# A change to a kernel

A Trainium2 kernel in Tile. Each change is traced through the code before it is run; then its result is given, and at the end why.

## The reference

~~~python
import jax, jax.numpy as jnp
from jax import lax
import numpy as np
D_MODEL = 1024
BATCH = 1
SEQ = 1024
DEPTH = 2
N_A = DEPTH // 2
N_B = DEPTH - N_A
CHUNK = 64
LEFT_CHUNKS = 8
BAND = (LEFT_CHUNKS + 1) * CHUNK
PAD = LEFT_CHUNKS * CHUNK
D_RNN = D_MODEL
LRU_BLOCKS = 8
LRU_BW = D_RNN // LRU_BLOCKS
CONV_W = 4
LRU_C = 8.0
N_HEADS = 16
HEAD_DIM = D_MODEL // N_HEADS
MAX_REL = 2 * CHUNK
MIN_REL = -(CHUNK - 1)
NREL = MAX_REL - MIN_REL + 1
D_FF = 4 * D_MODEL
EPS = 1e-6
kernel_name = 'yoco_rglru_chunk_relbias_hybrid'
def rmsnorm(x, g):
    xf = x.astype(jnp.float32)
    y = xf * lax.rsqrt(jnp.mean(xf * xf, axis=-1, keepdims=True) + EPS)
    return (y * g.astype(jnp.float32)).astype(x.dtype)
def causal_depthwise_conv(x, w, b):
    s = x.shape[1]
    xp = jnp.pad(x, ((0, 0), (CONV_W - 1, 0), (0, 0)))
    out = b + xp[:, 0:s] * w[0]
    for k in range(1, CONV_W):
        out = out + xp[:, k:k + s] * w[k]
    return out
def rg_lru(x, w_gate, b_gate, lam):
    bsz, s, _ = x.shape
    xf = x.astype(jnp.float32)
    xb = xf.reshape(bsz, s, LRU_BLOCKS, LRU_BW)
    g = jnp.einsum('bsnd,nde->bsne', xb, w_gate.astype(jnp.float32)) + b_gate.astype(jnp.float32)
    r = jax.nn.sigmoid(g[..., :LRU_BW]).reshape(bsz, s, D_RNN)
    i = jax.nn.sigmoid(g[..., LRU_BW:]).reshape(bsz, s, D_RNN)
    log_a = -LRU_C * r * jax.nn.softplus(-lam.astype(jnp.float32))
    a = jnp.exp(log_a)
    b = jnp.sqrt(-jnp.expm1(2.0 * log_a)) * (i * xf)
    def combine(left, right):
        a1, b1 = left
        a2, b2 = right
        return a1 * a2, a2 * b1 + b2
    _, h = lax.associative_scan(combine, (a, b), axis=1)
    return h.astype(x.dtype)
def recurrent_block(x, w_in, conv_w, conv_b, w_gate, b_gate, lam, w_out):
    u = x @ w_in
    gate, rec = u[..., :D_RNN], u[..., D_RNN:]
    rec = causal_depthwise_conv(rec, conv_w, conv_b)
    h = rg_lru(rec, w_gate, b_gate, lam)
    return (jax.nn.gelu(gate) * h) @ w_out
def shared_kv(x, kv_norm, w_kv, k_norm):
    bsz, s, _ = x.shape
    h = rmsnorm(x, kv_norm)
    kv = (h @ w_kv).reshape(bsz, s, 2, N_HEADS, HEAD_DIM)
    k = rmsnorm(kv[:, :, 0], k_norm)
    v = kv[:, :, 1]
    k = jnp.pad(k.transpose(0, 2, 1, 3), ((0, 0), (0, 0), (PAD, 0), (0, 0)))
    v = jnp.pad(v.transpose(0, 2, 1, 3), ((0, 0), (0, 0), (PAD, 0), (0, 0)))
    return k, v
def chunk_band_attention(q, k_pad, v_pad, rel_bias):
    bsz, s = q.shape[:2]
    nc = s // CHUNK
    qc = q.reshape(bsz, nc, CHUNK, N_HEADS, HEAD_DIM).transpose(1, 0, 3, 2, 4)
    qi = jnp.arange(CHUNK)[:, None]
    kj = jnp.arange(BAND)[None, :]
    dist = qi + PAD - kj
    idx = jnp.clip(dist, MIN_REL, MAX_REL) - MIN_REL
    bias = rel_bias.astype(jnp.float32)[:, idx]
    scale = HEAD_DIM ** -0.5
    def one_chunk(args):
        c, qb = args
        kb = lax.dynamic_slice_in_dim(k_pad, c * CHUNK, BAND, axis=2)
        vb = lax.dynamic_slice_in_dim(v_pad, c * CHUNK, BAND, axis=2)
        sc = jnp.einsum('bhqd,bhkd->bhqk', qb, kb).astype(jnp.float32) * scale + bias
        valid = (c * CHUNK - PAD + jnp.arange(BAND)) >= 0
        sc = jnp.where(valid, sc, -jnp.inf)
        p = jax.nn.softmax(sc, axis=-1).astype(vb.dtype)
        return jnp.einsum('bhqk,bhkd->bhqd', p, vb)
    o = lax.map(one_chunk, (jnp.arange(nc), qc))
    return o.transpose(1, 0, 3, 2, 4).reshape(bsz, s, N_HEADS * HEAD_DIM)
def sqrelu_mlp(x, w_up, w_down):
    return jnp.square(jax.nn.relu(x @ w_up)) @ w_down
def setup_inputs(seed: int = 0) -> dict:
    key = jax.random.key(seed)
    ks = jax.random.split(key, 24)
    f32 = jnp.float32
    def nrm(k, shape, fan_in):
        return jax.random.normal(k, shape, f32) * (fan_in ** -0.5)
    def gain(k, shape):
        return 1.0 + 0.05 * jax.random.normal(k, shape, f32)
    x = jax.random.normal(ks[0], (BATCH, SEQ, D_MODEL), f32)
    a_norm = gain(ks[1], (N_A, D_MODEL))
    a_w_in = nrm(ks[2], (N_A, D_MODEL, 2 * D_RNN), D_MODEL)
    a_conv_w = nrm(ks[3], (N_A, CONV_W, D_RNN), CONV_W)
    a_conv_b = 0.01 * jax.random.normal(ks[4], (N_A, D_RNN), f32)
    a_w_gate = nrm(ks[5], (N_A, LRU_BLOCKS, LRU_BW, 2 * LRU_BW), LRU_BW)
    a_b_gate = 0.01 * jax.random.normal(ks[6], (N_A, LRU_BLOCKS, 2 * LRU_BW), f32)
    u = jax.random.uniform(ks[7], (N_A, D_RNN), f32, 0.9, 0.999)
    base = u ** (1.0 / LRU_C)
    a_lambda = jnp.log(base) - jnp.log1p(-base)
    a_w_out = nrm(ks[8], (N_A, D_RNN, D_MODEL), D_RNN)
    kv_norm = gain(ks[9], (D_MODEL,))
    w_kv = nrm(ks[10], (D_MODEL, 2 * N_HEADS * HEAD_DIM), D_MODEL)
    k_norm = gain(ks[11], (HEAD_DIM,))
    b_norm = gain(ks[12], (N_B, D_MODEL))
    b_w_q = nrm(ks[13], (N_B, D_MODEL, N_HEADS * HEAD_DIM), D_MODEL)
    b_q_norm = gain(ks[14], (N_B, HEAD_DIM))
    b_rel_bias = 0.1 * jax.random.normal(ks[15], (N_B, N_HEADS, NREL), f32)
    b_w_o = nrm(ks[16], (N_B, N_HEADS * HEAD_DIM, D_MODEL), N_HEADS * HEAD_DIM)
    mlp_norm = gain(ks[17], (DEPTH, D_MODEL))
    w_up = nrm(ks[18], (DEPTH, D_MODEL, D_FF), D_MODEL)
    w_down = nrm(ks[19], (DEPTH, D_FF, D_MODEL), D_FF)
    return {'x': x, 'a_norm': a_norm, 'a_w_in': a_w_in, 'a_conv_w': a_conv_w,
            'a_conv_b': a_conv_b, 'a_w_gate': a_w_gate, 'a_b_gate': a_b_gate,
            'a_lambda': a_lambda, 'a_w_out': a_w_out, 'kv_norm': kv_norm, 'w_kv': w_kv,
            'k_norm': k_norm, 'b_norm': b_norm, 'b_w_q': b_w_q, 'b_q_norm': b_q_norm,
            'b_rel_bias': b_rel_bias, 'b_w_o': b_w_o, 'mlp_norm': mlp_norm,
            'w_up': w_up, 'w_down': w_down}
def reference(x, a_norm, a_w_in, a_conv_w, a_conv_b, a_w_gate, a_b_gate, a_lambda,
              a_w_out, kv_norm, w_kv, k_norm, b_norm, b_w_q, b_q_norm, b_rel_bias,
              b_w_o, mlp_norm, w_up, w_down):
    bsz, s, _ = x.shape
    h = x
    k_pad = None
    v_pad = None
    for l in range(DEPTH):
        if l < N_A:
            h = h + recurrent_block(rmsnorm(h, a_norm[l]), a_w_in[l], a_conv_w[l], a_conv_b[l],
                                    a_w_gate[l], a_b_gate[l], a_lambda[l], a_w_out[l])
        else:
            if l == N_A:
                k_pad, v_pad = shared_kv(h, kv_norm, w_kv, k_norm)
            j = l - N_A
            q = (rmsnorm(h, b_norm[j]) @ b_w_q[j]).reshape(bsz, s, N_HEADS, HEAD_DIM)
            q = rmsnorm(q, b_q_norm[j])
            o = chunk_band_attention(q, k_pad, v_pad, b_rel_bias[j])
            h = h + o @ b_w_o[j]
        h = h + sqrelu_mlp(rmsnorm(h, mlp_norm[l]), w_up[l], w_down[l])
    return h
_drawn_inputs = setup_inputs
def setup_inputs(seed=0):
    import zlib
    import numpy as np
    out = dict(_drawn_inputs(seed))
    spreads = {}
    factors = {'a_b_gate': 8.0,
     'kv_norm': 5.237,
     'k_norm': 8.0,
     'b_norm': 8.0,
     'b_q_norm': 8.0,
     'b_rel_bias': 8.0}
    for name, (base, spread) in spreads.items():
        noise = np.random.default_rng([zlib.crc32(name.encode()), seed]).standard_normal(out[name].shape)
        drawn = base * np.exp(spread * noise) if base else spread * noise
        out[name] = __import__('jax').numpy.asarray(drawn.astype(out[name].dtype))
    for name, factor in factors.items():
        out[name] = (out[name] * factor).astype(out[name].dtype)
    return out
~~~

## The kernel

This version passes the check below. Lines that stand in the diff are not repeated here, as marked.

~~~python
from contextlib import ExitStack
import concourse.bass as bass
import concourse.tile as tile
from concourse import mybir
from concourse._compat import with_exitstack
from concourse.masks import make_identity
F32 = mybir.dt.float32
F32R = mybir.dt.float32r
AF = mybir.ActivationFunctionType
ALU = mybir.AluOpType
P = 128
T = 1024
D = 1024
NF = 8
H2 = 512
# ... lines 16 to 22 stand in the diff
NVEC = 13
@with_exitstack
def tile_yoco_rglru_chunk_attention(
    ctx: ExitStack,
    tc: tile.TileContext,
    xT: bass.AP,
    w_in: bass.AP,
    w_gate: bass.AP,
    w_out: bass.AP,
    w_kv: bass.AP,
    w_q: bass.AP,
    w_o: bass.AP,
    w_up: bass.AP,
    w_down: bass.AP,
    vecs: bass.AP,
    hnorm: bass.AP,
    relb: bass.AP,
    outT: bass.AP,
):
    nc = tc.nc
# ... lines 43 to 55 stand in the diff
    def gf(s="g"):
# ... lines 57 to 72 stand in the diff
    pool.memset(eps, EPS)
    bdiag = cp.tile([P, P], F32R, name="bdiag")
    pool.memset(bdiag.bitcast(F32), 0.0)
    pool.memset(bdiag.bitcast(F32)[0:64, 0:64], 1.0)
# ... lines 77 to 87 stand in the diff
            pool.tensor_tensor(raw, raw, gain.unsqueeze(2).broadcast_to([P, NF, P]), ALU.mult)
# ... lines 89 to 100 stand in the diff
            pe.matmul(ps, lhsT=wl[:, k0 + k, :], rhs=xh, start=False, stop=k == n - 1)
    def split(src, gain=None):
        h = gr("h")
        l = gr("l")
        if gain is None:
            act.activation(h, src, AF.Copy)
            dve.tensor_tensor(l, src, h.bitcast(F32), ALU.subtract)
        else:
# ... lines 109 to 130 stand in the diff
            r = gf("rneg")
            act.activation(r, s, AF.Ln, scale=1.0 / D, bias=eps)
# ... lines 133 to 149 stand in the diff
    sp8 = cp.tile([P, NF], F32, name="sp8")
    e0 = cp.tile([P, NF], F32, name="e0")
    e1 = cp.tile([P, NF], F32, name="e1")
    e2 = cp.tile([P, NF], F32, name="e2")
    dve.tensor_scalar(e0, lam, -1.0, None, ALU.mult)
    dve.tensor_tensor(e1, e0, lam, ALU.max)
    act.activation(e1, e1, AF.Exp, scale=-1.0)
    dve.tensor_scalar(e2, e1, 2.0, None, ALU.add)
    dve.reciprocal(e2, e2)
    dve.tensor_tensor(e1, e1, e2, ALU.mult)
    dve.tensor_tensor(e2, e1, e1, ALU.mult)
    dve.tensor_scalar(sps, e2, 1.0 / 19, 1.0 / 17, ALU.mult, ALU.add)
    for m in (15, 13, 11, 9, 7, 5, 3, 1):
        dve.tensor_tensor(sps, sps, e2, ALU.mult)
        dve.tensor_scalar(sps, sps, 1.0 / m, None, ALU.add)
    dve.scalar_tensor_tensor(sps, sps, 2.0, e1, ALU.mult, ALU.mult)
    dve.scalar_tensor_tensor(sps, e0, 0.0, sps, ALU.max, ALU.add)
# ... lines 167 to 184 stand in the diff
            act.activation(
                ct, rec[h][:, 0:H2], AF.Identity,
                scale=vec[:, V_CW, n : n + 1], bias=vec[:, V_CB, n : n + 1],
            )
            for k in range(1, 4):
                dve.scalar_tensor_tensor(
                    ct, rec[h][:, k : k + H2], vec[:, V_CW + k, n : n + 1], ct, ALU.mult, ALU.add
                )
# ... lines 193 to 221 stand in the diff
            dve.scalar_tensor_tensor(q, q, 4.0, r[h], ALU.subtract, ALU.mult)
# ... lines 223 to 302 stand in the diff
                order += [(j, h) for h in range(2) for j in range(4, 8)]
            else:
                order = [(j, h) for j in range(NF) for h in range(2)]
# ... lines 306 to 500 stand in the diff
def _layout(inp):
    import numpy as np
    f = {k: np.asarray(v) for k, v in inp.items()}
    def blocks(w):
        nb = w.shape[1] // P
        return w.reshape(NF, P, nb, P).transpose(2, 1, 0, 3)
    a = {}
    a["xT"] = f["x"][0].T.reshape(NF, P, T)
    a["w_in"] = blocks(f["a_w_in"][0])
    a["w_gate"] = f["a_w_gate"][0].transpose(1, 0, 2)
    a["w_out"] = blocks(f["a_w_out"][0])
    a["w_kv"] = blocks(f["w_kv"])
    a["w_q"] = blocks(f["b_w_q"][0])
    a["w_o"] = blocks(f["b_w_o"][0])
    a["w_up"] = np.stack([blocks(f["w_up"][l]) for l in range(2)])
    a["w_down"] = np.stack(
        [
            f["w_down"][l].reshape(8, 4, P, 4, 2, P).transpose(0, 3, 2, 4, 1, 5).reshape(32, P, NF, P)
            for l in range(2)
        ]
    )
    rows = [f["a_norm"][0]] + [f["a_conv_w"][0][k] for k in range(4)] + [f["a_conv_b"][0]]
    rows += [f["a_b_gate"][0][:, :P].reshape(-1), f["a_b_gate"][0][:, P:].reshape(-1), f["a_lambda"][0]]
    rows += [f["kv_norm"], f["b_norm"][0], f["mlp_norm"][0], f["mlp_norm"][1]]
    a["vecs"] = np.stack([r.reshape(NF, P) for r in rows]).transpose(2, 0, 1)
    a["hnorm"] = np.stack([np.concatenate([g, g]) for g in (f["b_q_norm"][0], f["k_norm"])], axis=1)
    dist = np.arange(P)[:, None] + 512 - np.arange(640)[None, :]
    a["relb"] = f["b_rel_bias"][0][:, np.clip(dist, -63, 128) + 63]
    return {k: np.ascontiguousarray(a[k]) for k in _NAMES}
def kernel(**inputs):
    import numpy as np
    import concourse.bacc as bacc
    from concourse.bass_utils import run_bass_kernel_spmd
    nc = bacc.Bacc("TRN2", target_bir_lowering=False, num_devices=1)
    lay = _layout(inputs)
    arrays, args = {}, []
    for name in _NAMES:
        a = lay[name]
        arrays[f"in_{name}"] = a
        args.append(
            nc.dram_tensor(f"in_{name}", a.shape, mybir.dt.from_np(a.dtype), kind="ExternalInput").ap()
        )
    args.append(nc.dram_tensor("out_0", (NF, P, T), F32, kind="ExternalOutput").ap())
    with tile.TileContext(nc) as tc:
        tile_yoco_rglru_chunk_attention(tc, *args)
    r = run_bass_kernel_spmd(nc, [arrays], core_ids=[0])
    got = r.results[0]["out_0"]
    return np.ascontiguousarray(got.reshape(D, T).T).reshape(1, T, D)
~~~

## The check

Each version is built for the chip and then run in the instruction-level simulator with its race detector on. The run must end, and the outputs must be finite and agree with the reference within bounds. A version can fail by a data race, a semaphore race, a deadlock, NaN or inf, wrong values, a read of memory that it has not written, or a refusal by the build. The simulator fills memory that was never written with NaN and refuses most reads of bytes that still belong to an earlier tile. Tile gives a tile its slot at its first write; tiles of one tag take their slots in the order in which the code first writes them, while other ready work may be reordered; a deadlock over slots is found when the kernel is built.

## Change 1, to the kernel above

~~~diff
--- before.py
+++ after.py
@@ -16,7 +16,10 @@
 NH = 16
 HD = 64
 EPS = 1e-6
-NG = 66
+NG = 74
+NS = 7
+LAG = 3
+JP = 4
 NCHUNK = 8
 MASK = 1e30
 V_AN, V_CW, V_CB, V_BR, V_BI, V_LAM, V_KVN, V_BN, V_MN = 0, 1, 5, 6, 7, 8, 9, 10, 11
@@ -43,13 +46,14 @@
     act, dve, pool, pe = nc.scalar, nc.vector, nc.gpsimd, nc.tensor
     cp = ctx.enter_context(tc.tile_pool(name="cp", bufs=1))
     gp = ctx.enter_context(tc.tile_pool(name="gp", bufs=NG))
-    sp = ctx.enter_context(tc.tile_pool(name="sp", bufs=8))
+    sp = ctx.enter_context(tc.tile_pool(name="sp", bufs=NS))
     wp = ctx.enter_context(tc.tile_pool(name="wp", bufs=3))
-    tp = ctx.enter_context(tc.tile_pool(name="tp", bufs=8))
-    ps1 = ctx.enter_context(tc.tile_pool(name="ps1", bufs=4, space=bass.MemoryType.PSUM))
+    tp = ctx.enter_context(tc.tile_pool(name="tp", bufs=12))
+    ps1 = ctx.enter_context(tc.tile_pool(name="ps1", bufs=1, space=bass.MemoryType.PSUM))
     ps2 = ctx.enter_context(tc.tile_pool(name="ps2", bufs=2, space=bass.MemoryType.PSUM))
     dp = ctx.enter_context(tc.tile_pool(name="dp", bufs=1, space=bass.MemoryType.DRAM))
     cnt = [0]
+    ring = [0]
     def nm(s):
         cnt[0] += 1
         return f"{s}_{cnt[0]}"
@@ -57,16 +61,19 @@
         return gp.tile([P, H2], F32, tag="g", name=nm(s))
     def gr(s="r"):
         return gp.tile([P, H2], F32R, tag="g", name=nm(s))
-    def sf(w=640):
-        return sp.tile([P, w], F32, tag="s", name=nm("s"))
+    def sf(w=H2, s="s"):
+        return sp.tile([P, w], F32, tag="s", name=nm(s))
     def tiny():
         return tp.tile([P, 1], F32, tag="t", name=nm("t"))
-    def bank():
-        return ps1.tile([P, H2], F32, tag="ps", name=nm("ps"))
+    def bank(tag=None):
+        if tag is None:
+            tag = ("pj", "tp", "po", "tp")[ring[0] % 4]
+            ring[0] += 1
+        return ps1.tile([P, H2], F32, tag=tag, name=nm(tag), bufs=2 if tag == "tp" else 1)
+    def hs(h):
+        return slice(h * H2, (h + 1) * H2)
     vec = cp.tile([P, NVEC, NF], F32, name="vec")
-    act.dma_start(vec, vecs)
     hn = cp.tile([P, 2], F32, name="hn")
-    act.dma_start(hn, hnorm)
     ones = cp.tile([P, P], F32, name="ones")
     pool.memset(ones, 1.0)
     eps = cp.tile([P, 1], F32, name="eps")
@@ -77,11 +84,34 @@
     pool.memset(bdiag.bitcast(F32)[64:128, 64:128], 1.0)
     ident = cp.tile([P, P], F32, name="ident")
     make_identity(nc, ident)
-    gq = cp.tile([P, 1], F32, name="gq")
-    dve.tensor_scalar(gq, hn[:, 0:1], 0.125, None, ALU.mult)
-    gk = cp.tile([P, 1], F32, name="gk")
-    dve.tensor_scalar(gk, hn[:, 1:2], -1.0, None, ALU.mult)
-    def load_w(src, gain=None):
+    g_kv, g_q = vec[:, V_KVN, :], vec[:, V_BN, :]
+    wlist = [(w_in[NF], None, pool)]
+    for n in range(1, NF):
+        wlist.append((w_in[NF + n], None, pool))
+        if n >= LAG:
+            wlist.append((w_in[n - LAG], None, pool))
+    wlist += [(w_in[n], None, pool) for n in range(NF - LAG, NF)]
+    wlist += [(w_out[j], None, dve) for j in range(NF)]
+    def mlp_weights(layer):
+        for c in range(NCHUNK):
+            for m in range(4):
+                wlist.append((w_up[layer, c * 4 + m], None, dve))
+            for m in range(4):
+                wlist.append((w_down[layer, c * 4 + m], None, dve))
+    mlp_weights(0)
+    for t in range(NF):
+        wlist += [(w_q[t], g_q, dve), (w_kv[t], g_kv, dve), (w_kv[NF + t], g_kv, dve)]
+    wlist += [(w_o[j], None, dve) for j in range(JP)]
+    wlist.append((w_o[:, :, NF - 1, :].rearrange("j p m -> p j m"), None, dve))
+    wlist += [(w_o[j], None, dve) for j in range(JP, NF)]
+    mlp_weights(1)
+    ready = []
+    fetched = [0]
+    def fetch():
+        if fetched[0] == len(wlist):
+            return
+        src, gain, eng = wlist[fetched[0]]
+        fetched[0] += 1
         raw = wp.tile([P, NF, P], F32, tag="raw", name=nm("raw"), bufs=2)
         nc.sync.dma_start(raw, src)
         if gain is not None:
@@ -89,12 +119,16 @@
         wh = wp.tile([P, NF, P], F32R, tag="wh", name=nm("wh"))
         act.activation(wh, raw, AF.Copy)
         wl = wp.tile([P, NF, P], F32R, tag="wl", name=nm("wl"))
-        dve.tensor_tensor(wl, raw, wh.bitcast(F32), ALU.subtract)
-        return wh, wl
-    def mm3(ps, w, k0, xs, half):
+        eng.tensor_tensor(wl, raw, wh.bitcast(F32), ALU.subtract)
+        ready.append((wh, wl))
+    def next_w():
+        while len(ready) < 2 and fetched[0] < len(wlist):
+            fetch()
+        return ready.pop(0)
+    def mm3(ps, w, k0, xs, half, span=None):
         wh, wl = w
         n = len(xs)
-        for k in range(n):
+        for k in range(n) if span is None else span:
             xh, xl = xs[k][half]
             pe.matmul(ps, lhsT=wh[:, k0 + k, :], rhs=xh, start=k == 0, stop=False)
             pe.matmul(ps, lhsT=wh[:, k0 + k, :], rhs=xl, start=False, stop=False)
@@ -109,22 +143,24 @@
             act.activation(h, src, AF.Copy, scale=gain)
             dve.scalar_tensor_tensor(l, src, gain, h.bitcast(F32), ALU.mult, ALU.subtract)
         return h, l
+    def lnexp():
+        tc.keep_in_program_order(act.preload_act_table_set("natural_log_exp_and_others"))
     def newton(r, ssum, n):
-        t = sf(H2)
+        t = sf()
         dve.scalar_tensor_tensor(t, r, 0.5 / n, r, ALU.mult, ALU.mult)
         dve.scalar_tensor_tensor(t, ssum, n * EPS, t, ALU.add, ALU.mult)
         dve.scalar_tensor_tensor(r, t, 1.5, r, ALU.subtract, ALU.mult)
     class Norm:
         def __init__(self):
             self.acc = [None, None]
-        def add(self, half, x):
+        def add(self, half, x, eng=dve):
             if self.acc[half] is None:
                 self.acc[half] = gf("acc")
                 act.activation(self.acc[half], x, AF.Square)
             else:
-                q = sf(H2)
+                q = sf()
                 act.activation(q, x, AF.Square)
-                dve.tensor_tensor(self.acc[half], self.acc[half], q, ALU.add)
+                eng.tensor_tensor(self.acc[half], self.acc[half], q, ALU.add)
         def rneg(self, half):
             s = bank()
             pe.matmul(s, lhsT=ones, rhs=self.acc[half], start=True, stop=True)
@@ -133,17 +169,30 @@
             act.activation(r, r, AF.Exp, scale=-0.5)
             newton(r, s, D)
             return r
-    def hs(h):
-        return slice(h * H2, (h + 1) * H2)
+    lnexp()
     n1 = Norm()
     X = [[None, None] for _ in range(NF)]
+    xin = [[None, None] for _ in range(NF)]
     for h in range(2):
         for k in range(NF):
             xt = gf("x")
-            act.dma_start(xt, xT[k, :, hs(h)])
+            nc.sync.dma_start(xt, xT[k, :, hs(h)])
+            xin[k][h] = xt
+            if h == 0 and k == 0:
+                nc.sync.dma_start(vec, vecs)
+                fetch()
+            if h == 0 and k == 5:
+                nc.sync.dma_start(hn, hnorm)
             X[k][h] = split(xt, vec[:, V_AN, k : k + 1])
-            n1.add(h, xt)
-    R = [n1.rneg(h) for h in range(2)]
+    R = []
+    for h in range(2):
+        for k in range(NF):
+            n1.add(h, xin[k][h], pool if h else dve)
+        R.append(n1.rneg(h))
+    gq = cp.tile([P, 1], F32, name="gq")
+    gk = cp.tile([P, 1], F32, name="gk")
+    dve.tensor_scalar(gq, hn[:, 0:1], 0.125, None, ALU.mult)
+    dve.tensor_scalar(gk, hn[:, 1:2], -1.0, None, ALU.mult)
     lam = vec[:, V_LAM, :]
     sps = cp.tile([P, NF], F32, name="sps")
     sp4 = cp.tile([P, NF], F32, name="sp4")
@@ -167,18 +216,26 @@
     dve.tensor_scalar(sp4, sps, 4.0, None, ALU.mult)
     dve.tensor_scalar(sp8, sps, -8.0, None, ALU.mult)
     def rec_proj(n):
-        w = load_w(w_in[NF + n])
+        w = next_w()
         rec = []
         for h in range(2):
             ps = bank()
             mm3(ps, w, 0, X, h)
-            rt = gp.tile([P, H2 + 3], F32, tag="g", name=nm("rec"))
+            rt = sf(H2 + 3, "rec")
             if h == 0:
                 dve.memset(rt[:, 0:3], 0.0)
             else:
                 dve.tensor_copy(rt[:, 0:3], rec[0][:, H2 : H2 + 3])
             dve.scalar_tensor_tensor(rt[:, 3:], ps, -1.0, R[h], ALU.mult, ALU.mult)
             rec.append(rt)
+        graw = wp.tile([P, 2, P], F32, tag="graw", name=nm("graw"), bufs=1)
+        nc.sync.dma_start(graw, w_gate[:, n, :].rearrange("p (a b) -> p a b", a=2))
+        gh = wp.tile([P, 2, P], F32R, tag="gh", name=nm("gh"), bufs=2)
+        act.activation(gh, graw, AF.Copy)
+        gl = wp.tile([P, 2, P], F32R, tag="gl", name=nm("gl"), bufs=2)
+        pool.tensor_tensor(gl, graw, gh.bitcast(F32), ALU.subtract)
+        return rec, (gh, gl)
+    def conv(n, rec):
         c, cs = [], []
         for h in range(2):
             ct = gf("c")
@@ -193,29 +250,27 @@
             c.append(ct)
             cs.append(split(ct))
         return c, cs
-    def lru(n, c, cs):
-        graw = wp.tile([P, 2, P], F32, tag="graw", name=nm("graw"), bufs=2)
-        nc.sync.dma_start(graw, w_gate[:, n, :].rearrange("p (a b) -> p a b", a=2))
-        gh = wp.tile([P, 2, P], F32R, tag="gh", name=nm("gh"), bufs=2)
-        act.activation(gh, graw, AF.Copy)
-        gl = wp.tile([P, 2, P], F32R, tag="gl", name=nm("gl"), bufs=2)
-        dve.tensor_tensor(gl, graw, gh.bitcast(F32), ALU.subtract)
-        r, i, t, u = [], [], [], []
-        for h in range(2):
-            for e, dst, vb in ((0, r, V_BR), (1, i, V_BI)):
-                ps = bank()
-                mm3(ps, (gh, gl), e, [cs], h)
+    def gates(n, gw, c, cs):
+        r, i, t = [], [], []
+        for e, dst, vb in ((0, r, V_BR), (1, i, V_BI)):
+            ps = ps2.tile([P, 2 * H2], F32, tag="sc", name=nm("sc"))
+            for h in range(2):
+                mm3(ps[:, hs(h)], gw, e, [cs], h)
+            for h in range(2):
                 s = gf("sig")
-                act.activation(s, ps, AF.Sigmoid, bias=vec[:, vb, n : n + 1])
+                act.activation(s, ps[:, hs(h)], AF.Sigmoid, bias=vec[:, vb, n : n + 1])
                 dst.append(s)
         for h in range(2):
             tt = gf("tanh")
             act.activation(tt, r[h], AF.Tanh, scale=sp4[:, n : n + 1])
             t.append(tt)
+            pool.tensor_tensor(i[h], i[h], c[h], ALU.mult)
         for h in range(2):
             act.activation(r[h], r[h], AF.Exp, scale=sp8[:, n : n + 1])
-        for h in range(2):
-            pool.tensor_tensor(i[h], i[h], c[h], ALU.mult)
+        return r, i, t
+    def lru(r, i, t):
+        u, hh = [], []
+        for h in range(2):
             q = gf("q")
             dve.tensor_scalar(r[h], r[h], 1.0, None, ALU.add)
             dve.scalar_tensor_tensor(q, t[h], 1.0, r[h], ALU.add, ALU.mult)
@@ -223,80 +278,90 @@
             u.append(q)
         for h in range(2):
             act.activation(t[h], t[h], AF.Sqrt, scale=0.25)
-        hh = []
         for h in range(2):
             dve.tensor_scalar(r[h], u[h], -0.5, -1.0, ALU.mult, ALU.add)
             dve.scalar_tensor_tensor(t[h], t[h], -1.0, u[h], ALU.mult, ALU.mult)
-            dve.tensor_tensor(t[h], t[h], i[h], ALU.mult)
-            ht = gf("hs")
+            pool.tensor_tensor(t[h], t[h], i[h], ALU.mult)
+            ht = u[h]
             dve.tensor_tensor_scan(
                 ht, r[h], t[h], 0.0 if h == 0 else hh[0][:, H2 - 1 : H2], ALU.mult, ALU.add
             )
             hh.append(ht)
         return hh
-    HS = [None] * NF
-    prev = None
-    for n in range(NF):
-        cur = rec_proj(n)
-        if prev is not None:
-            HS[n - 1] = lru(n - 1, *prev)
-        prev = cur
-    Y = [[None, None] for _ in range(NF)]
-    for n in range(NF):
-        w = load_w(w_in[n])
+    def gelu_gate(n):
+        w = next_w()
         for h in range(2):
             ps = bank()
             mm3(ps, w, 0, X, h)
-            g = sf(H2)
+            g = sf()
             dve.scalar_tensor_tensor(g, ps, -1.0, R[h], ALU.mult, ALU.mult)
             act.activation(g, g, AF.Gelu_apprx_tanh)
-            if n == 0 and h == 0:
-                HS[NF - 1] = lru(NF - 1, *prev)
             dve.tensor_tensor(g, g, HS[n][h], ALU.mult)
             Y[n][h] = split(g)
-    def out_order():
-        full = [(j, h) for j in range(NF - 3) for h in range(2)]
-        return full + [(j, h) for h in range(2) for j in range(NF - 3, NF)]
-    def close(x, j, h, norm, gain):
-        norm.add(h, x)
-        return split(x, gain)
-    def proj_out(w_dram, Z, resid, mg):
-        norm = Norm()
-        XR = [[None, None] for _ in range(NF)]
-        XS = [[None, None] for _ in range(NF)]
-        rr = [None, None]
-        ws = {}
-        for j, h in out_order():
-            if j not in ws:
-                ws[j] = load_w(w_dram[j])
-            xo = sf(H2)
-            act.dma_start(xo, resid[j, :, hs(h)])
-            ps = bank()
-            mm3(ps, ws[j], 0, Z, h)
+    HS = [None] * NF
+    Y = [[None, None] for _ in range(NF)]
+    prev = None
+    for n in range(NF + 1):
+        if n < NF:
+            rec, gw = rec_proj(n)
+        if prev is not None:
+            rit = gates(n - 1, *prev)
+        if n < NF:
+            prev = (gw, *conv(n, rec))
+        if n > 0:
+            HS[n - 1] = lru(*rit)
+        if LAG <= n < NF:
+            gelu_gate(n - LAG)
+    for n in range(NF - LAG, NF):
+        gelu_gate(n)
+    def out_order(j0):
+        full = [(j, h) for j in range(j0, NF - 2) for h in range(2)]
+        return full + [(j, h) for h in range(2) for j in range(NF - 2, NF)]
+    class Out:
+        def __init__(self, resid, mg):
+            self.resid, self.mg = resid, mg
+            self.norm = Norm()
+            self.XR = [[None, None] for _ in range(NF)]
+            self.XS = [[None, None] for _ in range(NF)]
+            self.rr = [None, None]
+        def first(self, ps, j, h):
+            xo = sf()
+            nc.sync.dma_start(xo, self.resid[j, :, hs(h)])
             xt = gf("xr")
             dve.tensor_tensor(xt, ps, xo, ALU.add)
-            XR[j][h] = xt
-            XS[j][h] = close(xt, j, h, norm, vec[:, V_MN + mg, j : j + 1])
+            self.XR[j][h] = xt
+        def last(self, j, h):
+            xt = self.XR[j][h]
+            self.norm.add(h, xt)
+            g = None if self.mg is None else vec[:, V_MN + self.mg, j : j + 1]
+            self.XS[j][h] = split(xt, g)
             if j == NF - 1:
-                rr[h] = norm.rneg(h)
-        return XR, XS, rr
-    def mlp(layer, XR, XS, rr, done):
+                self.rr[h] = self.norm.rneg(h)
+        def whole(self, Z, j0):
+            ws = {}
+            for j, h in out_order(j0):
+                if j not in ws:
+                    ws[j] = next_w()
+                ps = bank()
+                mm3(ps, ws[j], 0, Z, h)
+                self.first(ps, j, h)
+                self.last(j, h)
+    def mlp(o, done):
         for c in range(NCHUNK):
             HID = [[None, None] for _ in range(4)]
             for mp in range(2):
-                ws = [load_w(w_up[layer, c * 4 + 2 * mp + m]) for m in range(2)]
+                ws = [next_w() for m in range(2)]
                 for h, m in ((0, 0), (0, 1), (1, 0), (1, 1)):
                     ps = bank()
-                    mm3(ps, ws[m], 0, XS, h)
-                    m = 2 * mp + m
-                    z = sf(H2)
-                    dve.scalar_tensor_tensor(z, ps, 0.0, rr[h], ALU.max, ALU.mult)
+                    mm3(ps, ws[m], 0, o.XS, h)
+                    z = sf()
+                    dve.scalar_tensor_tensor(z, ps, 0.0, o.rr[h], ALU.max, ALU.mult)
                     hh = gr("hid")
                     act.activation(hh, z, AF.Square)
                     pool.tensor_tensor(z, z, z, ALU.mult)
                     hl = gr("hid")
                     dve.tensor_tensor(hl, z, hh.bitcast(F32), ALU.subtract)
-                    HID[m][h] = (hh, hl)
+                    HID[2 * mp + m][h] = (hh, hl)
             last = c == NCHUNK - 1
             if last:
                 order = [(j, h) for jp in range(2) for h in range(2) for j in (2 * jp, 2 * jp + 1)]
@@ -306,195 +371,256 @@
             ws = {}
             for j, h in order:
                 if j // 2 not in ws:
-                    ws[j // 2] = load_w(w_down[layer, c * 4 + j // 2])
+                    ws[j // 2] = next_w()
                 ps = bank()
                 mm3(ps, ws[j // 2], (j % 2) * 4, HID, h)
-                x = XR[j][h]
+                x = o.XR[j][h]
                 dve.tensor_tensor(x, ps, x, ALU.add)
                 if last:
                     done(j, h, x)
-    XR, XS, rr = proj_out(w_out, Y, xT, 0)
+    lnexp()
+    o1 = Out(xT, 0)
+    o1.whole(Y, 0)
     x2d = dp.tile([NF, P, T], F32, name="x2d")
     od = dp.tile([NF, P, T], F32, name="od")
-    n2 = Norm()
-    X = [[None, None] for _ in range(NF)]
-    R = [None, None]
+    o2 = Out(None, None)
     def done1(j, h, x):
-        act.dma_start(x2d[j, :, hs(h)], x)
-        X[j][h] = close(x, j, h, n2, None)
-        if j == NF - 1:
-            R[h] = n2.rneg(h)
-    mlp(0, XR, XS, rr, done1)
-    g_kv, g_q = vec[:, V_KVN, :], vec[:, V_BN, :]
-    def head_norm(w, h, gain):
-        ps = bank()
-        mm3(ps, w, 0, X, h)
-        q = gf("q")
-        dve.scalar_tensor_tensor(q, ps, -1.0, R[h], ALU.mult, ALU.mult)
-        sh = gr("sh")
-        act.activation(sh, q, AF.Square)
-        s = sf(H2)
-        pool.tensor_tensor(s, q, q, ALU.mult)
-        sl = gr("sl")
-        dve.tensor_tensor(sl, s, sh.bitcast(F32), ALU.subtract)
-        ss = bank()
-        pe.matmul(ss, lhsT=bdiag, rhs=sh, start=True, stop=False)
-        pe.matmul(ss, lhsT=bdiag, rhs=sl, start=False, stop=True)
-        r = gf("hr")
-        act.activation(r, ss, AF.Ln, scale=1.0 / HD, bias=eps)
-        act.activation(r, r, AF.Exp, scale=-0.5)
-        newton(r, ss, HD)
-        dve.scalar_tensor_tensor(q, q, gain, r, ALU.mult, ALU.mult)
-        return q
+        nc.sync.dma_start(x2d[j, :, hs(h)], x)
+        o2.XR[j][h] = x
+        o2.last(j, h)
+    mlp(o1, done1)
+    X, R = o2.XS, o2.rr
     EV, OD = slice(0, 64), slice(64, 128)
-    def project(t):
-        Q = [[None, None], [None, None]]
-        K = [[None, None], [None, None]]
-        KL = [None, None]
-        VS = [None, None]
-        w = load_w(w_q[t], g_q)
-        for h in range(2):
-            q = head_norm(w, h, gq)
-            for e, (mine, other) in enumerate(((EV, OD), (OD, EV))):
-                st = gr("qs")
+    SIDES = ((EV, OD), (OD, EV))
+    class Proj:
+        def __init__(self, t):
+            self.t = t
+            self.Q = [[None, None], [None, None]]
+            self.K = [[None, None], [None, None]]
+            self.KL = [None, None]
+            self.VS = [None, None]
+        def normed(self, q, sh, sl, gain):
+            ss = bank("tp")
+            pe.matmul(ss, lhsT=bdiag, rhs=sh, start=True, stop=False)
+            pe.matmul(ss, lhsT=bdiag, rhs=sl, start=False, stop=True)
+            r = gf("hr")
+            act.activation(r, ss, AF.Ln, scale=1.0 / HD, bias=eps)
+            act.activation(r, r, AF.Exp, scale=-0.5)
+            newton(r, ss, HD)
+            dve.scalar_tensor_tensor(q, q, gain, r, ALU.mult, ALU.mult)
+        def post(self, kind, h, q, sh, sl):
+            if kind == 2:
+                pt = bank("tp")
+                for b in range(4):
+                    pe.transpose(pt[:, b * P : (b + 1) * P], q[:, b * P : (b + 1) * P], ident)
+                pv = pt.rearrange("p (b f) -> p b f", b=4)
+                vs = []
+                for e in range(2):
+                    st = gr("vs").rearrange("p (b f) -> p b f", b=4)
+                    hi, lo = st[:, :, e * 64 : e * 64 + 64], st[:, :, 64 - e * 64 : 128 - e * 64]
+                    src = pv[:, :, e * 64 : e * 64 + 64]
+                    act.activation(hi, src, AF.Copy)
+                    dve.tensor_tensor(lo, src, hi.bitcast(F32), ALU.subtract)
+                    vs.append(st)
+                self.VS[h] = vs
+                return
+            self.normed(q, sh, sl, gk if kind else gq)
+            kl = gr("kl") if kind else None
+            for e, (mine, other) in enumerate(SIDES):
+                st = gr("st")
                 act.activation(st[mine], q[mine], AF.Copy)
-                dve.tensor_tensor(st[other], q[mine], st[mine].bitcast(F32), ALU.subtract)
-                Q[e][h] = st
-        w = load_w(w_kv[t], g_kv)
-        for h in range(2):
-            k = head_norm(w, h, gk)
-            kl = gr("kl")
-            for e, (mine, other) in enumerate(((EV, OD), (OD, EV))):
-                st = gr("ks")
-                act.activation(st[mine], k[mine], AF.Copy)
-                act.activation(st[other], k[mine], AF.Copy)
-                dve.tensor_tensor(kl[mine], k[mine], st[mine].bitcast(F32), ALU.subtract)
-                K[e][h] = st
-            KL[h] = kl
-        w = load_w(w_kv[NF + t], g_kv)
-        for h in range(2):
-            ps = bank()
-            mm3(ps, w, 0, X, h)
-            v = sf(H2)
-            dve.scalar_tensor_tensor(v, ps, -1.0, R[h], ALU.mult, ALU.mult)
-            pt = bank()
-            for b in range(4):
-                pe.transpose(pt[:, b * P : (b + 1) * P], v[:, b * P : (b + 1) * P], ident)
-            pv = pt.rearrange("p (b f) -> p b f", b=4)
-            vs = []
-            for e in range(2):
-                st = gr("vs").rearrange("p (b f) -> p b f", b=4)
-                hi, lo = st[:, :, e * 64 : e * 64 + 64], st[:, :, 64 - e * 64 : 128 - e * 64]
-                src = pv[:, :, e * 64 : e * 64 + 64]
-                act.activation(hi, src, AF.Copy)
-                dve.tensor_tensor(lo, src, hi.bitcast(F32), ALU.subtract)
-                vs.append(st)
-            VS[h] = vs
-        return Q, K, KL, VS
+                if kind:
+                    act.activation(st[other], q[mine], AF.Copy)
+                    dve.tensor_tensor(kl[mine], q[mine], st[mine].bitcast(F32), ALU.subtract)
+                    self.K[e][h] = st
+                else:
+                    dve.tensor_tensor(st[other], q[mine], st[mine].bitcast(F32), ALU.subtract)
+                    self.Q[e][h] = st
+            self.KL[h] = kl if kind else None
+        def steps(self):
+            pending = None
+            for kind in range(3):
+                w = next_w()
+                for h in range(2):
+                    ps = bank("pj")
+                    for p in range(4):
+                        mm3(ps, w, 0, X, h, range(2 * p, 2 * p + 2))
+                        if p == 1 and pending is not None:
+                            self.post(*pending)
+                        if p < 3:
+                            yield
+                    q = gf("q")
+                    dve.scalar_tensor_tensor(q, ps, -1.0, R[h], ALU.mult, ALU.mult)
+                    sh = sl = None
+                    if kind < 2:
+                        sh = gr("sh")
+                        act.activation(sh, q, AF.Square)
+                        s = sf()
+                        pool.tensor_tensor(s, q, q, ALU.mult)
+                        sl = gr("sl")
+                        dve.tensor_tensor(sl, s, sh.bitcast(F32), ALU.subtract)
+                    pending = (kind, h, q, sh, sl)
+                    yield
+            self.post(*pending)
+            yield
     def bias_tile(hd):
         b = sf(640)
-        row = relb[hd]
-        act.dma_start(b, bass.AP(tensor=row.tensor, offset=row.offset, ap=[[1, P], [1, 640]]))
+        nc.sync.dma_start(b, relb[hd])
+        pool.tensor_scalar(b, b, -1.0, 1.0, ALU.mult, ALU.mult)
+        pool.memset(b[0:64, 576:640], MASK)
+        pool.memset(b[64:128, 0:64], MASK)
         return b
-    def attend(t, proj):
-        Q, K, KL, VS = proj
-        o = [gf("o") for _ in range(2)]
-        for e in range(2):
-            mine = (EV, OD)[e]
-            other = (OD, EV)[e]
-            hd = 2 * t + e
-            bias = sf(640)
-            act.dma_start(bias, relb[hd])
-            pool.tensor_scalar(bias, bias, -1.0, 1.0, ALU.mult, ALU.mult)
-            pool.memset(bias[0:64, 576:640], MASK)
-            pool.memset(bias[64:128, 0:64], MASK)
+    class Fill:
+        def __init__(self, gen, total, slots):
+            self.gen, self.total, self.slots = gen, total, slots
+            self.at = self.done = 0
+        def __call__(self):
+            self.at += 1
+            want = self.total * self.at // self.slots
+            while self.done < want and next(self.gen, 0) != 0:
+                self.done += 1
+        def drain(self):
+            for _ in self.gen:
+                pass
+    def scores(pr, e, h, u, bias, fill):
+        mine = SIDES[e][0]
+        probs = []
+        for i in (4 * h + 2 * u, 4 * h + 2 * u + 1):
+            k0 = max(0, i - 4) * P
+            k1 = (i + 1) * P
+            wdt = k1 - k0
+            ps = ps2.tile([P, 2 * H2], F32, tag="sc", name=nm("sc"))
+            qc = slice((i % 4) * P, (i % 4 + 1) * P)
+            for kh in range(2):
+                a, b = max(k0, kh * H2), min(k1, (kh + 1) * H2)
+                if a >= b:
+                    continue
+                kc = slice(a - kh * H2, b - kh * H2)
+                pe.matmul(ps[:, a:b], lhsT=pr.Q[e][h][:, qc], rhs=pr.K[e][kh][:, kc], start=True, stop=False)
+                pe.matmul(ps[:, a:b], lhsT=pr.Q[e][h][mine, qc], rhs=pr.KL[kh][mine, kc], start=False, stop=True)
+            sc = sf(640, "sc")
+            mx = tiny()
+            dve.tensor_tensor_reduce(
+                sc[:, :wdt], ps[:, k0:k1], bias[:, 640 - wdt : 640],
+                scale=1.0, scalar=3e38, op0=ALU.add, op1=ALU.min, accum_out=mx,
+            )
+            sm = tiny()
+            act.activation(sc[:, :wdt], sc[:, :wdt], AF.Exp, scale=-1.0, bias=mx, accum_out=sm)
+            dve.reciprocal(sm, sm)
+            pool.tensor_scalar(sc[:, :wdt], sc[:, :wdt], sm, 1.0, ALU.mult, ALU.mult)
+            probs.append((i, k0 // P, sc))
+            fill()
+        return probs
+    def spread(probs, u, fill):
+        i0 = probs[0][0]
+        full = list(range(max(0, i0 - 3), i0 + 1))
+        jobs = [[(kb, qi) for kb in full[g : g + 2] for qi in range(2)] for g in range(0, len(full), 2)]
+        edge = [(i0 + 1, 1)] + ([(i0 - 4, 0)] if i0 >= 4 else [])
+        jobs.append(edge)
+        parts = []
+        for job in jobs:
+            pt = bank("tp")
+            for g, (kb, qi) in enumerate(job):
+                i, kb0, sc = probs[qi]
+                pe.transpose(pt[:, g * P : (g + 1) * P], sc[:, (kb - kb0) * P : (kb - kb0 + 1) * P], ident)
+            n = len(job) * P
+            ph, pl = gr("ph"), gr("pl")
+            act.activation(ph[:, :n], pt[:, :n], AF.Copy)
+            dve.tensor_tensor(pl[:, :n], pt[:, :n], ph[:, :n].bitcast(F32), ALU.subtract)
+            if job is edge:
+                parts += [(kb, ph, pl, g * P, P, u * 256 + qi * P) for g, (kb, qi) in enumerate(job)]
+            else:
+                parts += [(job[g][0], ph, pl, g * P, 256, u * 256) for g in range(0, len(job), 2)]
+        fill()
+        return parts
+    def weigh(pr, e, po, parts):
+        for x, (kb, ph, pl, off, wid, col) in enumerate(parts):
+            st = pr.VS[kb // 4][e][:, kb % 4, :]
+            last = x == len(parts) - 1
+            pe.matmul(po[:, col : col + wid], lhsT=st, rhs=ph[:, off : off + wid], start=x == 0, stop=False)
+            pe.matmul(po[:, col : col + wid], lhsT=st, rhs=pl[:, off : off + wid], start=False, stop=last)
+    o3 = Out(x2d, 1)
+    OS = [[None, None] for _ in range(NF)]
+    def wo_steps():
+        for j in range(JP):
+            w = next_w()
             for h in range(2):
-                po = bank()
-                for pr in range(2):
-                    probs = []
-                    for i in (4 * h + 2 * pr, 4 * h + 2 * pr + 1):
-                        k0 = max(0, i - 4) * P
-                        k1 = (i + 1) * P
-                        wdt = k1 - k0
-                        ps = ps2.tile([P, 2 * H2], F32, tag="sc", name=nm("sc"))
-                        qc = slice((i % 4) * P, (i % 4 + 1) * P)
-                        for kh in range(2):
-                            a, b = max(k0, kh * H2), min(k1, (kh + 1) * H2)
-                            if a >= b:
-                                continue
-                            kc = slice(a - kh * H2, b - kh * H2)
-                            pe.matmul(ps[:, a - kh * H2 + kh * H2 : b], lhsT=Q[e][h][:, qc], rhs=K[e][kh][:, kc], start=True, stop=False)
-                            pe.matmul(ps[:, a : b], lhsT=Q[e][h][mine, qc], rhs=KL[kh][mine, kc], start=False, stop=True)
-                        sc = sf(640)
-                        mx = tiny()
-                        dve.tensor_tensor_reduce(
-                            sc[:, :wdt], ps[:, k0:k1], bias[:, 640 - wdt : 640],
-                            scale=1.0, scalar=3e38, op0=ALU.add, op1=ALU.min, accum_out=mx,
-                        )
-                        sm = tiny()
-                        act.activation(sc[:, :wdt], sc[:, :wdt], AF.Exp, scale=-1.0, bias=mx, accum_out=sm)
-                        dve.reciprocal(sm, sm)
-                        pool.tensor_scalar(sc[:, :wdt], sc[:, :wdt], sm, 1.0, ALU.mult, ALU.mult)
-                        probs.append((i, k0 // P, sc))
-                    i0 = probs[0][0]
-                    lo = max(0, i0 - 4)
-                    full = list(range(max(0, i0 - 3), i0 + 1))
-                    cols = pr * 256
-                    groups = [full[g : g + 2] for g in range(0, len(full), 2)]
-                    parts = []
-                    for grp in groups:
-                        pt = bank()
-                        for gi, kb in enumerate(grp):
-                            for qi, (i, kb0, sc) in enumerate(probs):
-                                pe.transpose(
-                                    pt[:, gi * 256 + qi * P : gi * 256 + (qi + 1) * P],
-                                    sc[:, (kb - kb0) * P : (kb - kb0 + 1) * P], ident,
-                                )
-                        n = len(grp) * 256
-                        ph, pl = gr("ph"), gr("pl")
-                        act.activation(ph[:, :n], pt[:, :n], AF.Copy)
-                        dve.tensor_tensor(pl[:, :n], pt[:, :n], ph[:, :n].bitcast(F32), ALU.subtract)
-                        for gi, kb in enumerate(grp):
-                            parts.append((kb, ph, pl, gi * 256, 256, cols))
-                    pt = bank()
-                    edge = [(i0 + 1, 1)]
-                    if i0 >= 4:
-                        edge.append((i0 - 4, 0))
-                    for gi, (kb, qi) in enumerate(edge):
-                        i, kb0, sc = probs[qi]
-                        pe.transpose(
-                            pt[:, gi * P : (gi + 1) * P], sc[:, (kb - kb0) * P : (kb - kb0 + 1) * P], ident
-                        )
-                    n = len(edge) * P
-                    ph, pl = gr("ph"), gr("pl")
-                    act.activation(ph[:, :n], pt[:, :n], AF.Copy)
-                    dve.tensor_tensor(pl[:, :n], pt[:, :n], ph[:, :n].bitcast(F32), ALU.subtract)
-                    for gi, (kb, qi) in enumerate(edge):
-                        parts.append((kb, ph, pl, gi * P, P, cols + qi * P))
-                    for pi, (kb, ph, pl, off, wid, col) in enumerate(parts):
-                        st = VS[kb // 4][e][:, kb % 4, :]
-                        pe.matmul(po[:, col : col + wid], lhsT=st, rhs=ph[:, off : off + wid], start=pi == 0, stop=False)
-                        pe.matmul(po[:, col : col + wid], lhsT=st, rhs=pl[:, off : off + wid], start=False, stop=pi == len(parts) - 1)
-                tmp = sf(H2)
-                act.activation(tmp[mine], po[other], AF.Copy)
-                dve.tensor_tensor(o[h][mine], po[mine], tmp[mine], ALU.add)
-        for h in range(2):
-            act.dma_start(od[t, :, hs(h)], o[h])
-    cur = project(0)
-    for t in range(NF):
-        attend(t, cur)
-        if t + 1 < NF:
-            cur = project(t + 1)
-    OS = [[None, None] for _ in range(NF)]
-    for k in range(NF):
-        for h in range(2):
-            ot = sf(H2)
-            act.dma_start(ot, od[k, :, hs(h)])
+                ps = bank("pj")
+                for p in range(4):
+                    wh, wl = w
+                    for k in range(2 * p, min(2 * p + 2, NF - 1)):
+                        xh, xl = OS[k][h]
+                        pe.matmul(ps, lhsT=wh[:, k, :], rhs=xh, start=k == 0, stop=False)
+                        pe.matmul(ps, lhsT=wh[:, k, :], rhs=xl, start=False, stop=False)
+                        pe.matmul(ps, lhsT=wl[:, k, :], rhs=xh, start=False, stop=k == NF - 2)
+                    if p < 3:
+                        yield
+                o3.first(ps, j, h)
+                yield
+    def reload(k):
+        for h in range(2):
+            ot = sf()
+            nc.sync.dma_start(ot, od[k, :, hs(h)])
             OS[k][h] = split(ot)
-    XR, XS, rr = proj_out(w_o, OS, x2d, 1)
+    projs = [Proj(0)]
+    for _ in projs[0].steps():
+        pass
+    units = [(t, e, h, u) for t in range(NF) for e in range(2) for h in range(2) for u in range(2)]
+    biases = {0: bias_tile(0)}
+    fill = None
+    def fresh(t):
+        if t < NF - 1:
+            projs.append(Proj(t + 1))
+            return Fill(projs[t + 1].steps(), 25, 22)
+        for k in range(NF - 2):
+            reload(k)
+        return Fill(wo_steps(), 8 * JP, 24)
+    fill = fresh(0)
+    cur = scores(projs[0], 0, 0, 0, biases[0], lambda: None)
+    o = po = None
+    for x, (t, e, h, u) in enumerate(units):
+        if (e, h, u) == (0, 0, 0):
+            o = [gf("o") for _ in range(2)]
+        if (h, u) == (0, 1) and 2 * t + e + 1 < NH:
+            biases[2 * t + e + 1] = bias_tile(2 * t + e + 1)
+        nxt = None
+        if x + 1 < len(units):
+            t2, e2, h2, u2 = units[x + 1]
+            if t2 != t:
+                fill.drain()
+                fill = fresh(t2)
+            nxt = scores(projs[t2], e2, h2, u2, biases[2 * t2 + e2], fill)
+        parts = spread(cur, u, fill)
+        if u == 0:
+            po = bank("po")
+        weigh(projs[t], e, po, parts)
+        if u == 1:
+            mine, other = SIDES[e]
+            tmp = sf()
+            act.activation(tmp[mine], po[other], AF.Copy)
+            dve.tensor_tensor(o[h][mine], po[mine], tmp[mine], ALU.add)
+            if e == 1:
+                if t < NF - 2:
+                    nc.sync.dma_start(od[t, :, hs(h)], o[h])
+                else:
+                    OS[t][h] = split(o[h])
+        cur = nxt
+    fill.drain()
+    wl7 = next_w()
+    for j in range(JP):
+        for h in range(2):
+            ps = bank()
+            xh, xl = OS[NF - 1][h]
+            pe.matmul(ps, lhsT=wl7[0][:, j, :], rhs=xh, start=True, stop=False)
+            pe.matmul(ps, lhsT=wl7[0][:, j, :], rhs=xl, start=False, stop=False)
+            pe.matmul(ps, lhsT=wl7[1][:, j, :], rhs=xh, start=False, stop=True)
+            xt = o3.XR[j][h]
+            dve.tensor_tensor(xt, ps, xt, ALU.add)
+            o3.last(j, h)
+    o3.whole(OS, JP)
     def done2(j, h, x):
         nc.sync.dma_start(outT[j, :, hs(h)], x)
-    mlp(1, XR, XS, rr, done2)
+    mlp(o3, done2)
 _NAMES = [
     "xT", "w_in", "w_gate", "w_out", "w_kv", "w_q", "w_o", "w_up", "w_down", "vecs", "hnorm", "relb",
 ]
~~~

### Trace

1. The hunks in order:
   - Constants: `NG` 66→74, `NS = 7`, `LAG = 3`, `JP = 4`.
   - Pools: sp 8→7, tp 8→12, ps1 now has tags pj/tp/po.
   - Helpers: `sf` takes a width and name, `bank(tag)` rotates tags, and the `vec` and `hn` loads move.
   - `load_w` becomes `wlist`/`fetch`/`next_w`. `mm3` gains `span`.
   - `lnexp` preloads a table. `Norm.add` gains an engine.
   - The input loop, `rec_proj`/`conv`/`gates`/`lru`/`gelu_gate` and their pipeline, the `Out` class and `mlp` are rewritten.
   - Attention becomes `Proj.steps`, `Fill`, `scores`, `spread`, `weigh`, and w_o is partly interleaved.

2. Space. PSUM: pj 1 + tp 2 + po 1 = 4 banks; `sc` is [P,1024] fp32, two banks × 2 = 4. The total is exactly 8.
   SBUF per partition:
   - gp 74×2048 = 151552. The 515-wide `rec` left this tag, so 2048 is its maximum.
   - sp 7×2560 = 17920.
   - wp: raw 8192 + wh 12288 + wl 12288 + graw 1024 + gh 2048 + gl 2048 = 37888.
   - tp 12×32 = 384.
   - cp: vec 416, ones/bdiag/ident 1536, ten small tiles of 32 = 320, total 2272.

   The sum is 210016. The Trainium skill (SBUF) gives about 208 KiB = 212992 usable. It fits, with about 2,800 to spare.

3. Weight order: does every `next_w` pop the block its caller wants? `wlist` starts at w_in[8], then 9, 10, 11, 0, 12, 1, … 15, 4, then 5, 6, 7. Consumption is rec 0, 1, 2, 3, gelu 0, …, rec 7, gelu 4, gelu 5–7. These match. w_out 0..7 matches the first appearances in `out_order(0)`. Each chunk takes 4 up then 4 down. Each t takes q, k, v with gains g_q, g_kv, g_kv. Then come w_o 0–3, the k=7 slab, w_o 4–7, and the second MLP. The slab `w_o[:, :, 7, :]` as `p j m` is [128,8,128], the shape of `raw`, and `wl7[0][:, j, :]` indexes it by j.

4. Weight slots (3). At (7,0) in `whole`, w6 and w7 are held and one more block is fetched: 3. In `mlp`, the second `next_w` holds up0, up1 and fetches up2: 3. The tail of the last chunk holds down2, down3 and one ahead: 3. No fourth is needed. gh/gl: gw(n-1) and gw(n), two of two.

5. First writers. `vec` is read by `split(xt, vec[...])`; its DMA is issued in the same trip k=0, before that split. `hn` loads at k=5, and `gq`, `gk` follow the loop. `g_kv`, `g_q` are only views until the later fetches. No early read is visible.

6. g slots, recurrence. X 32 + R 2 = 34. At n=7: Y[0..3] 16, HS[4],HS[5] 4, c(6)/cs 6, r/i/t 6 make 66. conv(7)'s 6 give at most 72 before c(6) is released. `lru` adds 2 after the c(6) readers are past: 68. `ht = u[h]` overwrites u only after both reads of u in that trip. After gelu 7 only Y's 32 are held, because X and R have had their last reads. No overrun.

7. g slots, `whole(Y, 0)`. Y 32, acc 2, twelve (xr,h,l) units = 36, so 70. (6,0) makes 73. At (7,0) the matmuls are the last readers of Y[.][0], so 16 slots return before `xr` is written. The old 66 with `NF - 3` reached 67 by the same sum; there the matmuls for (6,0), (7,0) need only banks and weights and can go ahead to free Y. The new count does not even need that. The peak is 73 of 74.

8. MLP. XR 16 + XS 32 + rr 2 + HID 16 = 66. In the last chunk old XS and rr have had their last reads, and new XS 32 + acc 2 + rr 2 + XR 16 + HID 16 = 68.

9. Attention g slots. X and R 34 stay, and one Proj holds Q4+K4+KL2+VS4 = 14. For t≥1 `Fill` has 3 calls before unit 1 and then 3 per unit. At x=3's spread it is call 15, want 25·15//22 = 17: Q 4, K h0 with kl 3, pending q/sh/sl 3. The old Proj holds 10 because Q[0], K[0] are finished, with o 1 and parts 6: 61. At call 22 the old Proj holds 8, the new one 14, q 1, o 2: 59. Steps total 6·4+1 = 25, as passed. For t=0 there are 21 calls; `drain` does the remainder before unit 8's scores.

10. sp slots (7), the tightest pool. During x=1, bias 0 and bias 1 are both live, with two current probs and two next probs: 6. `fill()` inside the second score tile needs either s or newton's t, never both, because `s` is last read by `sl` before the yield and t lives only in `normed`: 7. `tmp` comes after `spread` has consumed the current probs. `xo` and `ot` are also single. Exactly 7, so no slot cycle. The tiny tag never approaches 12.

11. Does interleaving break PSUM accumulation? An open `pj` group spans yields, while post and spread use `tp`, scores use `sc`, and weigh uses `po`; the four are different banks. In `po`, u=1's start clears the bank's bits, but the Trainium skill (PSUM) says only bits are cleared, not data, and u=0's columns are complete. The first part is always a full 256-column job, so every column of u is overwritten before edge parts add. For i0=0: full [0], edge (1,1); for i0=4: full 1..4, edge (5,1),(0,0). All are correct. In `gates`, each half of `sc` is one bank with its own start.

12. Does `wo_steps` meet an unset `OS[6]`? Three calls fall before OS[6][1] is assigned, want 32·3//24 = 4, so only (j=0,h=0) runs, through k=6. That reads OS[6][0], set at unit 5 of t=6. OS[6][1] is first read at step 8, call 6, after its split. `reload` covers k 0..5, whose `od` writes precede it. k=7 is added by the slab, `stop` falls at k=6, and `last` runs only after that addition. Values agree.

13. Tail g slots: OS 32 + XR 8 + XS 16 + acc 2 = 58. Four units of `whole(OS,4)` make 70, and (6,0) makes 73. (7,0) frees 16 first. This is again within 74.

14. Engine legality. New Pool operands (`wl`, `gl`, acc, `t[h]*i[h]`) are all SBUF. PSUM is read by DVE or ACT only, one PSUM input each. `st`/`kl` inputs share `mine` partitions. No sync DMA touches PSUM. `Fill`'s `next(gen, 0) != 0` counts a yielded None as a step and stops at exhaustion. `preload_act_table_set` and `keep_in_program_order` are library calls whose bodies are not printed; nothing printed shows them refused.

15. Weighing. No fault was found. The riskiest spots are the 7-slot `sp` tag in `scores` with `fill`, closed by `sl` ending `s` before the yield, and the 73-of-74 count, closed by the (7,0) matmuls freeing half of Y or OS. The unseen remainder is the SBUF margin and the two table-preload calls. The forecast is that the version passes.

Verdict before the run: it passes the check (chance of passing: 85 in 100).

### Result

The version passed the check.

## Why change 1 passed

A near version produced NaN or inf:

~~~text
NonfiniteError: od_2590 has 65536 nan elements, 100%
~~~

From that version to this one:

~~~diff
--- before.py
+++ after.py
@@ -573,5 +573,5 @@
             projs.append(Proj(t + 1))
             return Fill(projs[t + 1].steps(), 25, 22)
-        for k in range(NF - 1):
+        for k in range(NF - 2):
             reload(k)
         return Fill(wo_steps(), 8 * JP, 24)
@@ -601,5 +601,5 @@
             dve.tensor_tensor(o[h][mine], po[mine], tmp[mine], ALU.add)
             if e == 1:
-                if t < NF - 1:
+                if t < NF - 2:
                     nc.sync.dma_start(od[t, :, hs(h)], o[h])
                 else:
~~~

The place most easily broken is the hand-over to the last head pair. `fresh(t2)` is called inside the iteration of the last unit of t=6, ahead of that unit's `spread`, `weigh` and `split(o[h])`. Whatever it reloads must already be in DRAM.

`for k in range(NF - 2)` reloads k=0..5 only, and each of those pairs was stored in an earlier t. For t=6, `if t < NF - 2` is false, so `OS[t][h] = split(o[h])` keeps the pair in SBUF. `wo_steps` starts early but reaches `OS[6][1]` only at its eighth step, in call 6. Just three calls, worth four steps, come before the assignment.

The near version had `range(NF - 1)` and `t < NF - 1`. There `reload(6)` reads `od[6, :, hs(1)]` in code order before the store of that half. The first half was stored at unit 5. The unwritten half is 128 × 512 = 65536 elements, exactly the count in the message, all NaN. The message names `od`; that it is pair 6, half 1 follows from the code. Dependencies follow code order, so Tile cannot make that read wait for a store traced after it.

The trace in hindsight. Step 12 decided it: `reload` stops at k=5, and `OS[6][1]` is read at step 8, call 6, after its split; the recount agrees.

Step 9 is false where it says "the old Proj holds 8". At call 22 the scores being issued are unit 7's, so `Q[1][0]` is finished too. What remains is Q 1, K 2, KL 2, VS 2 = 7. The step is also false in "o 2": `o[0]` had its last read at the end of unit 5, so only `o[1]` is held. With the step's q 1 kept, the total is 57 for t from 1 to 5, and at most 59 at t=6, where the two tiles of `OS[6][0]` are held as well; all are below 74.

The SBUF sum 210016, the peaks of 73 and the seven `sp` slots recount correctly. Step 14 rested on the unseen bodies of `preload_act_table_set` and `keep_in_program_order`; the pass settles that the build accepts them, along with the SBUF margin.

To carry over. When a software-pipelined loop starts the next stage's reloads before the current stage's stores in code order, check for each index and half that the DRAM store precedes the reload, and keep the last pair on chip if it does not.
